# A change to a kernel

A Trainium2 kernel in raw Bass. Each change is traced through the code before it is run; then its result is given, and at the end why.

## The inputs

From the reference program:

~~~python
D_MODEL = 1024
BATCH = 1
SEQ = 256
DEPTH = 1
GRID_W = 64
CTX_LEN = 256
HEAD_DIM = 64
ROPE_THETA = 10000.0
NORM_EPS = 1e-6
Q_BLOCK = 128
DIFF_HEADS = 4
DIFF_V_DIM = 2 * HEAD_DIM
DIFF_WIDTH = DIFF_HEADS * DIFF_V_DIM
GQA_Q_HEADS = 8
GQA_KV_HEADS = 2
GQA_GROUP = GQA_Q_HEADS // GQA_KV_HEADS
GQA_WIDTH = GQA_Q_HEADS * HEAD_DIM
MIX_WIDTH = DIFF_WIDTH + GQA_WIDTH
GQA_KV_WIDTH = GQA_KV_HEADS * HEAD_DIM
IN_COLS = 3 * DIFF_WIDTH + GQA_WIDTH + 2 * GQA_KV_WIDTH
_IN_SPLITS = (DIFF_WIDTH, 2 * DIFF_WIDTH, 3 * DIFF_WIDTH,
              3 * DIFF_WIDTH + GQA_WIDTH, 3 * DIFF_WIDTH + GQA_WIDTH + GQA_KV_WIDTH)
PEER_HEADS = 8
PEER_N_KEYS = 128
PEER_N_EXPERTS = PEER_N_KEYS * PEER_N_KEYS
PEER_QUERY_DIM = 256
PEER_HALF = PEER_QUERY_DIM // 2
PEER_TOPK = 16
PEER_CHUNK = 128
DEPTH_2 = 2
MIX_WIDTH_2 = D_MODEL
FOURIER_WIDTH = MIX_WIDTH_2 // 2
N_HEADS = (MIX_WIDTH_2 - FOURIER_WIDTH) // HEAD_DIM
N_KV_HEADS = 2
KV_GROUP = N_HEADS // N_KV_HEADS
BLOCK = 128
def setup_inputs(seed=0):
    out = dict(first_inputs(seed))
    for name, value in second_inputs(seed + 1).items():
        if name != "x":
            out[name + "_2"] = value
    return out
def setup_inputs(seed=0):
    import zlib
    import numpy as np
    out = dict(_drawn_inputs(seed))
    spreads = {}
    factors = {'norm1_g': 8.0,
     'norm2_g': 8.0,
     'diff_lq1': 8.0,
     'diff_lq2': 3.224,
     'diff_subln_g': 7.713,
     'gqa_q_norm_g': 8.0,
     'gqa_k_norm_g': 8.0,
     'peer_wq': 3.511,
     'peer_subkeys': 3.488,
     'peer_u': 3.946,
     'peer_v': 3.521,
     'norm1_2': 3.694,
     'b_fourier_2': 3.774,
     'q_norm_2': 8.0,
     'k_norm_2': 8.0,
     'sink_2': 8.0,
     'g_fourier_out_2': 6.167,
     'g_attn_out_2': 5.327,
     'norm2_2': 5.524,
     'conv_b_2': 5.462}
    for name, (base, spread) in spreads.items():
        noise = np.random.default_rng([zlib.crc32(name.encode()), seed]).standard_normal(out[name].shape)
        drawn = base * np.exp(spread * noise) if base else spread * noise
        out[name] = __import__('jax').numpy.asarray(drawn.astype(out[name].dtype))
    for name, factor in factors.items():
        out[name] = (out[name] * factor).astype(out[name].dtype)
    return out
~~~

## The kernel

This version passes the check below. Parts that the changes do not touch are left out, as marked.

~~~python
from contextlib import ExitStack
import numpy as np
# ... lines 3 to 8 stand in the diff
AX = mybir.AxisListType
P = 128
D = 1024
S = 256
NC = S // P
KD = D // P
# ... lines 15 to 20 left out
PH = 8
TOPK = 16
NKEY = 128
LAYERS = 2
FF = 2816
FT = FF // P
FW = 512
NEG = -3.0e38
RING = 4
SLOT = 4096
MOD_A = 4
MOD_B = 8
IN1 = 5
OUT1 = 2
B1_SLOTS = MOD_A + IN1 + MOD_B + OUT1
UP = FF // 256
DOWN = (FT + 3) // 4
LAYER_STEPS = 73 + 2 * FT
# ... lines 39 to 44 stand in the diff
CONST = dict(ident=128, c2=16, bmod=48, n1g=8, n2g=8, subg=1, lam=256, gqn=64, gkn=64,
             cos1=128, sin1=128, cos2=128, sin2=128, iota=16, mask=512, dfts=1024, fg=1024)
LPAR = dict(n1=8, n2=8, qn=64, kn=64, sink=8, gmix=8, bf=512, conv=FT * 8)
def offsets(widths):
    out, at = {}, 0
    for name, w in widths.items():
        out[name] = (at, w)
        at += w
    return out, at
CO, CW = offsets(CONST)
# ... lines 55 to 62 stand in the diff
QPAIRS = ((0, 1), (2, 3), (4, 5), (6,), (7,))
PB = (4, 5, 6)
def proj1_by_vector(step):
    b, j = PROJ1[step]
    return (b == 0 and j >= 2) or b == 4
class Chain:
    def __init__(self, eng, sem, passed):
        self.eng, self.sem, self.passed, self.base, self.n = eng, sem, passed, 0, 0
    def run(self, ins, settle=False):
        ins.then_inc(self.sem, 1)
        self.n += 1
        self.eng.wait_ge(self.sem, self.base + self.n)
# ... lines 75 to 79 left out
    def leave(self, trips):
        assert self.n == self.per, f"{self.n} steps, {self.per} declared"
        self.base, self.n = self.start + trips * self.per, 0
def program(nc, x, ctx, const, lpar, b1w, wq, sk, u, v, lw, out):
    with ExitStack() as stack:
        def sb(name, shape, dt=F32):
            return stack.enter_context(nc.sbuf_tensor(name, shape, dt))
# ... lines 87 to 95 stand in the diff
        lp = sb("lp", [P, LW])
        modrow = wqb[:, 0:4, :].rearrange("p a b -> p (a b)").rearrange("p (a b) -> p a b", a=2)
        sm = sb("sm", [P, 512])
        ids_u = sb("ids_u", [P, 2, TOPK], U32)
# ... lines 100 to 112 stand in the diff
                return a.rearrange("p (a b c) -> p a b c", a=shape[0], b=shape[1])
            return a
        def con(name):
            at, w = CO[name]
            return cst[:, at:at + w]
        def lpv(name):
            at, w = LO[name]
            return lp[:, at:at + w]
        ident = con("ident")
        small_at = [0]
        def small(*shape):
            n = int(np.prod(shape))
# ... lines 125 to 131 stand in the diff
        krow = area(48, 4, 640)
        vrow = area(58, 4, 640)
# ... lines 134 to 143 left out
        orow = area(40, NC, 1024)
        oT = area(48, KD, S)
# ... lines 146 to 158 stand in the diff
        kraw2 = area(16, NC, 128)
        qrow2 = area(17, NC, 512)
# ... lines 161 to 164 left out
        qT2 = area(28, 4, S)
        kT2 = area(32, 1, S)
# ... lines 167 to 179 stand in the diff
        modc = small(48, 2)
        scA = small(8, 2)
# ... lines 182 to 198 left out
        wts = sb("wts", [P, 2, TOPK])
        pz = sb("pz", [P, 2, 4])
        sval = sb("sval", [P, 2, TOPK])
# ... lines 202 to 214 stand in the diff
        act_step, dve_step, passed, pool_passed = sem("act_step"), sem("dve_step"), sem("passed"), sem("pool_passed")
        fills = sem("fills")
        silu_exp, silu_ready = sem("silu_exp"), sem("silu_ready")
        mod_used, modrow_out, modcol_done, mod_out, modA_ready = (sem(n) for n in (
            "mod_used", "modrow_out", "modcol_done", "mod_out", "modA_ready"))
        sq_done, var_ready, root_done = sem("sq_done"), sem("var_ready"), sem("root_done")
        rows_ready = sem("rows_ready")
        tile_done, tile_act, tile_dve = sem("tile_done"), sem("tile_act"), sem("tile_dve")
        proj_done, proj_act, proj_dve = sem("proj_done"), sem("proj_act"), sem("proj_dve")
        qk_ready = sem("qk_ready")
        lam_sum, lam_exp = sem("lam_sum"), sem("lam_exp")
        sc_done, mx_ready, exp_done, probs_ready = (sem(n) for n in ("sc_done", "mx_ready", "exp_done", "probs_ready"))
        pt_done, pt_act, pt_dve, pv_done, pv_out = (sem(n) for n in ("pt_done", "pt_act", "pt_dve", "pv_done", "pv_out"))
        gd_ready, gb_done, gb_out = sem("gd_ready"), sem("gb_done"), sem("gb_out")
        wo_done, wo_out = sem("wo_done"), sem("wo_out")
        q_done, q_out, s_done, topk_read = sem("q_done"), sem("q_out"), sem("s_done"), sem("topk_read")
        idu_ready, idv_ready = sem("idu_ready"), sem("idv_ready")
        best_ready, prob_done = sem("best_ready"), sem("prob_done")
        u_in = [sem(f"u_in{i}") for i in range(UR)]
        v_in = [sem(f"v_in{i}") for i in range(VR)]
        u_free, v_free = sem("u_free"), sem("v_free")
# ... lines 236 to 249 stand in the diff
        def lslot(j):
            return ring[:, (B1_SLOTS + j) % RING, :]
        def wait_slot(eng, n):
            eng.wait_ge(slot_in[n % RING], 16 * (n // RING + 1))
        def wait_lslot(eng, l, j):
            n = B1_SLOTS + j
            eng.wait_ge(slot_in[n % RING], l * (16 * LSLOTS // RING) + 16 * (n // RING + 1))
        def tile_free(pe, g, off=0):
            if g >= TB:
                prev = g - TB
                pe.wait_ge(tile_act if prev % 2 == 0 else tile_dve, off + prev // 2 + 1)
        def transposes(pe, g0, tiles, off=0):
            for i, blocks in enumerate(tiles):
                g = g0 + i
                tile_free(pe, g, off)
                for j, b in enumerate(blocks):
                    last = nc.tensor.transpose(ps[:, g % TB, j * P:(j + 1) * P], b, ident)
                last.then_inc(tile_done, 1)
        def leave(eng, ops, g0, parity, off=0):
            for i, parts in enumerate(ops):
                g = g0 + i
                if g % 2 != parity:
                    continue
                eng.wait_ge(tile_done, 2 * off + g + 1)
                for dst, lo, hi, scale, bias in parts:
                    src = ps[:, g % TB, lo:hi]
                    if parity == 0:
                        if bias is not None:
                            last = nc.scalar.activation(dst, src, ACT.Identity, bias=bias, scale=scale)
                        elif scale is not None:
                            last = nc.scalar.activation(dst, src, ACT.Copy, scale=scale)
                        else:
                            last = nc.scalar.activation(dst, src, ACT.Copy)
                    elif bias is not None:
                        last = nc.vector.tensor_scalar(dst, src, scale, bias, ALU.mult, ALU.add)
                    elif scale is not None:
                        last = nc.vector.tensor_scalar(dst, src, scale, None, ALU.mult)
                    else:
                        last = nc.vector.tensor_copy(dst, src)
                last.then_inc(tile_act if parity == 0 else tile_dve, 1)
        def row_tiles(rows, n=NC):
            return [[rows[:, j, k * P:(k + 1) * P] for j in range(n)] for k in range(KD)]
# ... lines 292 to 297 left out
        def ops_o():
            return [[(oT[:, k, :], 0, 256, con("subg") if k < DIFF else None, None)] for k in range(KD)]
        def ops_norm2():
# ... lines 301 to 315 stand in the diff
            act.wait_ge(pt_done, m + 1)
            if m >= 2:
                act.wait_ge(pv_done, m - 1)
            nc.scalar.activation(PT[:, m % 2, 0, :], ps[:, 4, :], ACT.Copy).then_inc(pt_act, 1)
# ... lines 320 to 335 left out
        def _(sp):
            sp.dma_start(cst[:, :], const).then_inc(const_in, 16)
            def b1_used(n):
                if n < MOD_A:
                    sp.wait_ge(mod_used, n + 1)
                elif n < MOD_A + IN1:
                    sp.wait_ge(proj_done, sum(b <= n - MOD_A for b, _ in PROJ1))
                elif n < MOD_A + IN1 + MOD_B:
                    sp.wait_ge(mod_used, n - IN1 + 1)
# ... lines 345 to 362 stand in the diff
                src = lw[l, j, :, 0:w] if isinstance(l, int) else \
                    lw[bass.ds(l, 1), j, :, 0:w].rearrange("a p n -> (a p) n")
                sp.dma_start(ring[:, n % RING, 0:w], src).then_inc(slot_in[n % RING], 16)
            for n in range(B1_SLOTS):
                if n >= RING:
                    b1_used(n - RING)
                w = 2048 if n == MOD_A + 1 else SLOT
# ... lines 370 to 384 stand in the diff
                    l_used(l, j - RING)
                    load_layer(l, j)
                for j in range(RING):
# ... lines 388 to 392 left out
            sp.wait_ge(l_x, LAYERS)
            sp.dma_start(out.rearrange("(c p) d -> p c d", p=P), xr[:, :, :]).then_inc(out_done, 16)
            sp.wait_ge(out_done, 16)
        @block.gpsimd
        def _(pool):
            nc.gpsimd.memset(zero, 0.0).then_inc(fills, 1)
            nc.gpsimd.memset(ones, 1.0).then_inc(fills, 1)
# ... lines 400 to 412 stand in the diff
                if with_u:
# ... lines 414 to 423 left out
            pool.wait_ge(tile_act, (T_ROWS + 4) // 2)
# ... lines 425 to 432 left out
        def _(pe):
# ... lines 434 to 560 left out
            pe.wait_ge(rows_ready, 3)
            transposes(pe, T_NORM2, row_tiles(xn2))
            pe.wait_ge(tile_act, (T_NORM2 + 8) // 2)
# ... lines 564 to 569 left out
            pe.wait_ge(tile_act, (T_ROWS + 4) // 2)
            pe.wait_ge(tile_dve, (T_ROWS + 4) // 2)
            pe.wait_ge(sk_in, 16)
            def keys(h):
# ... lines 574 to 582 left out
                for c in range(NC):
                    for s in range(2):
                        at = (2 * c + s) * NKEY
# ... lines 586 to 590 left out
            def experts(n, c, close=False):
                for k in range(TOPK):
                    pe.wait_ge(diag_ready, 16 * n + k + 1)
# ... lines 594 to 600 stand in the diff
            keys(1)
            with pe.Fori(0, PH - 2) as i:
# ... lines 603 to 613 left out
            last.then_inc(gb_done, 1)
            pe.wait_ge(gb_out, 2)
            with pe.Fori(0, LAYERS) as l:
                off = l * (L_TILES // 2)
                def drained(g):
                    pe.wait_ge(tile_act, off + (T_BASE + g) // 2)
                    pe.wait_ge(tile_dve, off + (T_BASE + g) // 2)
                def group(bank, w, lhs, rhs, n):
# ... lines 622 to 641 stand in the diff
                    tile_free(pe, g, off)
# ... lines 643 to 646 left out
                pe.wait_ge(l_qk, l + 1)
# ... lines 648 to 650 left out
                drained(L_QK + 4)
                def fourier(f):
# ... lines 653 to 669 left out
                    else:
                        pe.wait_ge(l_yfo, 2 * l + 1)
                    wf = lslot(4)[:, 0:2048].rearrange("p (k n) -> p k n", k=4)
                    group(5, 512, lambda k: yT[:, k, c * P:(c + 1) * P], lambda k: wf[:, k, :], 4).then_inc(l_yf, 1)
# ... lines 674 to 694 left out
                for m in range(8):
# ... lines 696 to 700 left out
                    for g in range(2):
                        for kc in range(NC):
                            at = (2 * g + kc) * P
# ... lines 704 to 707 left out
                    if m >= 1:
# ... lines 709 to 751 stand in the diff
            act.dma_start(xr[:, :, :], x.rearrange("(c p) d -> p c d", p=P)).then_inc(x_in, 16)
            act.dma_start(ctxr, ctx.rearrange("(c p) d -> p c d", p=P)).then_inc(ctx_in, 16)
# ... lines 754 to 765 left out
            def mod_row_out(i, bank):
# ... lines 767 to 769 left out
                nc.scalar.activation(modrow[0:2, i % 2, :], ps[0:2, bank, :], ACT.Copy).then_inc(modrow_out, 1)
# ... lines 771 to 780 left out
            for step, (b, j) in enumerate(PROJ1):
                if proj1_by_vector(step):
                    continue
                act.wait_ge(proj_done, step + 1)
                src = ps[:, PB[step % 3], :]
                if b == 0:
                    nc.scalar.activation(krow[:, j, 0:512], src, ACT.Copy).then_inc(proj_act, 1)
# ... lines 788 to 840 left out
            def diagonals(n, c):
                act.wait_ge(w_ready, n + 1)
                for k in range(TOPK):
                    act.wait_ge(v_free, 16 * n + k - 3 + VR)
# ... lines 845 to 873 left out
            with act.Fori(0, LAYERS) as l:
                off = l * (L_TILES // 2)
                chain.enter(l, 7)
                act.wait_ge(l_par, l + 1)
# ... lines 878 to 888 stand in the diff
                            nc.scalar.activation(kraw2[:, c, :], src[:, 0:128], ACT.Copy)
                            nc.scalar.activation(vrow2[:, c, :], src[:, 128:256], ACT.Copy).then_inc(lproj_out, 1)
                        else:
                            nc.scalar.activation(urow[:, c, :], src, ACT.Copy).then_inc(lproj_out, 1)
                    if b == 1:
# ... lines 894 to 899 stand in the diff
                for m in range(8):
# ... lines 901 to 908 left out
                    last.then_inc(l_exp, 1)
# ... lines 910 to 915 stand in the diff
                    nc.scalar.activation(PT2[:, m % 2, :], ps[:, 6 + m % 2, :], ACT.Copy).then_inc(l_pto, 1)
                act.wait_ge(l_pvo, l * 8 + 8)
                for c in range(NC):
                    for half in range(2):
# ... lines 920 to 923 left out
                            last.then_inc(sq_done, 1)
# ... lines 925 to 953 stand in the diff
            chain = Chain(dve, dve_step, passed)
# ... lines 955 to 986 left out
            dve.sem_inc(u_free, UR)
            dve.sem_inc(v_free, VR)
# ... lines 989 to 1019 left out
            for step, (b, j) in enumerate(PROJ1):
# ... lines 1021 to 1025 left out
                dst = krow[:, j, 0:512] if b == 0 else qrow[:, j - 2, 0:512]
# ... lines 1027 to 1105 left out
            def gated(row, banks, call0):
                for i, (c, n, bank) in enumerate(banks):
                    dst = xr[:, c, n * 512:(n + 1) * 512]
# ... lines 1109 to 1120 left out
            last.then_inc(rows_ready, 1)
# ... lines 1122 to 1129 left out
            def topk(n, h, c):
# ... lines 1131 to 1150 left out
                V.scalar_tensor_tensor(ids_u[:, c, :], pick[:, 0, :], float(NKEY), pick[:, 1, :], ALU.mult, ALU.add)\
                    .then_inc(idu_ready, 1)
# ... lines 1153 to 1159 stand in the diff
                        dve.wait_ge(idu_ready, n + 1)
                        if not (isinstance(n, int) and n < 2):
                            dve.wait_ge(v_free, 16 * (n - 1) + VR)
                        V.tensor_copy(ids_v[:, c, :], ids_u[:, c, :]).then_inc(idv_ready, 1)
                dve.wait_ge(u_free, 16 * n + 16 + UR)
                dve.sem_inc(dots_ready, 1)
# ... lines 1166 to 1189 left out
            dve.wait_ge(gb_done, 2)
            V.tensor_copy(g2b.rearrange("p (b n) -> p b n", b=2), ps[:, 2:4, :]).then_inc(gb_out, 1)
            dve.wait_ge(gb_out, 2)
            dve.wait_ge(v_free, 16 * STAGES + VR)
# ... lines 1194 to 1203 left out
            with dve.Fori(0, LAYERS) as l:
                off = l * (L_TILES // 2)
                chain.enter(l, LAYER_STEPS)
                V.tensor_copy(lp[:, :], lps[:, bass.ds(l, 1), :].rearrange("p a n -> p (a n)")).then_inc(l_par, 1)
                def normed(call):
# ... lines 1209 to 1211 left out
                    for c in range(NC):
                        last = V.tensor_scalar(xnl[:, c, :], xr[:, c, :], rstd[:, c:c + 1], None, ALU.mult)
# ... lines 1214 to 1224 stand in the diff
                    run(V.tensor_tensor(r3, r3, rstd[:, r0:r0 + nh].unsqueeze(2).broadcast_to([P, nh, HD]), ALU.mult))
                    run(V.tensor_tensor(r3, r3, lpv(gain).unsqueeze(1).broadcast_to([P, nh, HD]), ALU.mult))
# ... lines 1227 to 1231 left out
                last.then_inc(l_qk, 1)
                leave(dve, ops_at(), T_BASE + L_AT, 1, off)
                leave(dve, ops_lqk(), T_BASE + L_QK, 1, off)
                def lrows(m):
# ... lines 1236 to 1241 left out
                    if m in (4, 6):
                        n = m // 2 - 2
                        dve.wait_ge(l_yf, 2 * l + n + 1)
                        V.tensor_tensor(mixr[:, n, 0:512], ps[:, 5, :], lpv("bf"), ALU.add).then_inc(l_yfo, 1)
# ... lines 1246 to 1261 left out
                for m in range(8):
                    dve.wait_ge(l_exp, l * 8 + m + 1)
                    if m >= 2:
                        dve.wait_ge(l_pvo, l * 8 + m - 1)
                    run(V.tensor_tensor(rz[:, m % 2, :], zs[:, m % 2, :], zk[:, m % 2, :], ALU.add))
# ... lines 1267 to 1272 stand in the diff
                dve.wait_ge(sq_done, l * 4 + 8)
                variance(4, FW)
                newton(4, l * 4 + 8)
                for c in range(NC):
                    for half in range(2):
# ... lines 1278 to 1295 stand in the diff
                        dve.wait_ge(up_mid, l * 2 * FT + 2 * ft + t + 1)
                        cx = conv[:, ft % 2, t, :]
                        hx = ps[:, 2 * (ft % 2) + t, 0:S]
                        run(V.scalar_tensor_tensor(cx[:, 1:S], hx[:, 0:S - 1], cv[:, ft, 4 * t:4 * t + 1], cx[:, 1:S],
# ... lines 1300 to 1310 stand in the diff
                dve.wait_ge(dn_out, 4 * l + 4)
                dve.sem_inc(l_x, 1)
# ... lines 1313 to 1329 left out
def kernel(**inp):
# ... lines 1331 to 1337 left out
    def rows(vec):
        return np.broadcast_to(vec.reshape(1, -1), (P, vec.size))
    def ktiles(w):
        return w.reshape(-1, P, w.shape[1]).transpose(1, 0, 2).reshape(P, -1)
# ... lines 1342 to 1344 left out
    def swap_heads(m, axis):
        shape = m.shape
        m = np.moveaxis(m, axis, 0)
        rest = m.shape[1:]
# ... lines 1349 to 1356 left out
    const = dict(
        ident=np.eye(P, dtype=np.float32),
# ... lines 1359 to 1375 left out
    sk = np.ascontiguousarray(a["peer_subkeys"][0].reshape(2 * PH, NKEY, P).transpose(2, 0, 1).reshape(P, -1))
    lw, lpar = [], []
    for l in range(LAYERS):
# ... lines 1379 to 1381 left out
        up, down = a["w_up_2"][l], a["w_down_2"][l]
        s = [ktiles(swap_heads(w2[:, FW:FW + 512], 1)), ktiles(w2[:, FW + 512:]), ktiles(w2[:, 0:FW])]
        s.append(np.concatenate([ktiles(cd), ktiles(-sd)], axis=1))
# ... lines 1385 to 1392 stand in the diff
        taps = np.concatenate([cw, cb[None]], axis=0).reshape(4, 2, FT, P).transpose(3, 2, 1, 0).reshape(P, -1)
        lpar.append(np.concatenate([
# ... lines 1395 to 1407 left out
~~~

## The check

Each version is built for the chip and then run in the instruction-level simulator with its race detector on. The run must end, and the outputs must be finite and agree with the reference within bounds. A version can fail by a data race, a semaphore race, a deadlock, NaN or inf, wrong values, a read of memory that it has not written, or a refusal by the build. The simulator fills memory that was never written with NaN and refuses most reads of bytes that still belong to an earlier tile. The race detector takes semaphore waits and drains, with what follows from them, as order. Queue order serves between TensorE's matmuls and transposes, except in the row-tile case below; on another engine it does not order a compute instruction's write after an earlier compute instruction's read, whatever the distance. It also counts as data races, when nothing orders them, two engines on one PSUM bank and 32-partition quadrant, reads included; two matmuls from different row tiles of one tiling mode into one bank and quadrant; and two Pool instructions in which different Q7 cores both read or both write the same 16 partitions, the cores being counted from each operand's start partition. A wait on an engine's compute instruction covers its earlier compute instructions. Most reads of SBUF or PSUM bytes last written under another tensor's name are refused, padding included.

## Change 1, to the kernel above

~~~diff
--- before.py
+++ after.py
@@ -3,6 +3,7 @@
 import concourse.bass as bass
 from concourse import mybir
 F32 = mybir.dt.float32
+F32R = mybir.dt.float32r
 U32 = mybir.dt.uint32
 ALU = mybir.AluOpType
 ACT = mybir.ActivationFunctionType
@@ -39,6 +40,18 @@
 LSLOTS = 3 + 1 + 1 + 2 + UP + DOWN
 assert LSLOTS % RING == 0
 HALF_SLOTS = (1, 4, LSLOTS - 1)
+PIECE = 1024
+PIECES = 3
+SPLIT = [(0, 4), (1, 2), (2, 4), (5, 4), (6, 4)] + [(7 + j, 4) for j in range(UP)] \
+    + [(7 + UP + j, min(4, FT - 4 * j)) for j in range(DOWN)]
+PIECE_AT = [(j, q) for j, n in SPLIT for q in range(n)]
+PL = len(PIECE_AT)
+def slot_end(j):
+    return sum(n for i, n in SPLIT if i <= j)
+P_O, P_UP, P_DOWN = slot_end(2), slot_end(6), slot_end(6 + UP)
+assert PL % PIECES == 0
+S_NORM1, S_MIX, S_NORM2 = 0, 8, 16
+S_TILES = 24
 UR = 8
 VR = 8
 STAGES = NC * PH
@@ -55,8 +68,8 @@
 LO, LW = offsets(LPAR)
 T_NORM1, T_QK, T_O, T_NORM2, T_ROWS = 0, 8, 18, 26, 34
 T_BASE = 38
-L_NORM1, L_AT, L_QK, L_MIX, L_NORM2 = 0, 8, 12, 16, 24
-L_TILES = 32
+L_AT, L_QK = 0, 4
+L_TILES = 8
 TB = 4
 PROJ1 = ([(0, j) for j in range(4)] + [(1, j) for j in range(4)] + [(2, j) for j in (2, 3)]
          + [(3, j) for j in range(4)] + [(4, j) for j in (2, 3)])
@@ -87,9 +100,12 @@
         def sem(name):
             return stack.enter_context(nc.semaphore(name))
         ring = sb("ring", [P, RING, SLOT])
-        arena = sb("arena", [P, 20 * 1024])
+        with nc.sbuf_tensor("arena", [P, 82 * 256], F32) as arena, nc.sbuf_tensor("hT", [P, KD, S], F32) as hT:
+            pass
+        arena_r = sb("arena_r", [P, 82 * 256], F32R)
+        hH = sb("hH", [P, KD, S], F32R)
+        skb = sb("skb", [P, 2 * PH * NKEY])
         xr = sb("xr", [P, NC, D])
-        hT = sb("hT", [P, KD, S])
         wqb = sb("wqb", [P, KD, 256])
         cst = sb("cst", [P, CW])
         lps = sb("lps", [P, LAYERS, LW])
@@ -100,13 +116,11 @@
         ids_v = sb("ids_v", [P, 2, TOPK], U32)
         pos = sb("pos", [P, 2, TOPK], U32)
         sidx = sb("sidx", [P, 2, TOPK], U32)
-        wk = sb("wk", [P, 1280])
-        qTs = sb("qTs", [P, 2, S])
-        diag = sb("diag", [P, 4, P])
+        wk = sb("wk", [P, 2 * P])
         ps = stack.enter_context(nc.psum_tensor("ps", [P, 8, 512], F32))
-        def area(kb, *shape):
+        def area(kb, *shape, of=arena):
             n = int(np.prod(shape))
-            a = arena[:, kb * 256:kb * 256 + n]
+            a = of[:, kb * 256:kb * 256 + n]
             if len(shape) == 2:
                 return a.rearrange("p (a b) -> p a b", a=shape[0])
             if len(shape) == 3:
@@ -125,7 +139,7 @@
             a = sm[:, small_at[0]:small_at[0] + n]
             small_at[0] += n
             return a.rearrange("p (a b) -> p a b", a=shape[0]) if len(shape) == 2 else a
-        ctxr = area(0, NC, D)
+        ctxr = skb[:, :].rearrange("p (c d) -> p c d", c=NC)
         xn1 = area(8, 4, D)
         hT1 = area(24, KD, 512)
         qrow = area(40, NC, 1024)
@@ -146,13 +160,14 @@
         g1b = area(68, D)
         diag1 = area(72, 8, P)
         xn2 = area(0, NC, D)
-        urows = area(0, UR, D)
-        vrows = area(32, VR, D)
+        row_ring = [ring[:, (B1_SLOTS + i) % RING, j * D:(j + 1) * D] for i in range(RING) for j in range(SLOT // D)]
+        urows, vrows = row_ring[0:UR], row_ring[UR:UR + VR]
+        diag = area(58, 4, P)
+        qTs = area(60, 2, S)
         hrow = area(64, NC, D)
-        skT = area(72, 2 * PH, NKEY)
+        skT = skb[:, :].rearrange("p (h n) -> p h n", n=NKEY)
         g2b = area(0, D)
         diag2 = area(4, 8, P)
-        xf = area(8, NC, D)
         xnl = area(0, NC, D)
         urow = area(8, NC, FW)
         qraw2 = area(12, NC, 512)
@@ -167,13 +182,18 @@
         AT = area(33, 4, 512)
         yT = area(41, 4, S)
         mixr = area(45, NC, 1024)
-        mixT = area(53, KD, S)
-        S2 = area(61, 2, 512)
-        E2 = area(65, 2, 512)
-        PT2 = area(69, 2, 512)
-        actT = area(0, FT, S)
-        conv = area(22, 2, 2, S)
-        sig = area(26, 2, S)
+        mixH = area(28, KD, S, of=arena_r)
+        mixL = area(36, KD, S, of=arena_r)
+        S2 = area(0, 2, 512)
+        E2 = area(4, 2, 512)
+        PT2 = area(8, 2, 512)
+        hL = area(44, KD, S, of=arena_r)
+        actH = area(0, FT, S, of=arena_r)
+        actL = area(22, FT, S, of=arena_r)
+        conv = area(52, 2, 2, S)
+        sig = area(56, 2, S)
+        wH = [area(58 + 8 * i, PIECE, of=arena_r) for i in range(PIECES)]
+        wL = [area(62 + 8 * i, PIECE, of=arena_r) for i in range(PIECES)]
         junk = area(28, D)
         silu = small(8, 2)
         sil2 = small(8, 2)
@@ -202,13 +222,13 @@
         sif = sb("sif", [P, 2, TOPK])
         posf = sb("posf", [P, 2, TOPK])
         pick = sb("pick", [P, 2, TOPK])
-        repl = wk[:, 0:256]
-        cand = wk[:, 256:512]
-        hot = wk[:, 512:1024]
-        zero = wk[:, 1024:1152]
-        ones = wk[:, 1152:1280]
+        hot = area(76, 512)
+        repl = area(78, 256)
+        cand = area(79, 256)
+        zero = wk[:, 0:P]
+        ones = wk[:, P:2 * P]
         rope_t = [area(26, 512), area(28, 512)]
-        rope_t2 = [area(73, 512), area(75, 512)]
+        rope_t2 = [area(53, 512), area(55, 512)]
         const_in, x_in, ctx_in, lpar_in, sk_in, wq_in = (sem(n) for n in (
             "const_in", "x_in", "ctx_in", "lpar_in", "sk_in", "wq_in"))
         slot_in = [sem(f"slot_in{i}") for i in range(RING)]
@@ -236,14 +256,16 @@
         dots_ready, gelu_done, w_ready = sem("dots_ready"), sem("gelu_done"), sem("w_ready")
         diag_ready = sem("diag_ready")
         x_final = sem("x_final")
-        l_rows, lproj_done, lproj_out, l_qk, l_u = (sem(n) for n in ("l_rows", "lproj_done", "lproj_out", "l_qk", "l_u"))
+        l_rows, lproj_out, l_qk = (sem(n) for n in ("l_rows", "lproj_out", "l_qk"))
+        w_hi, w_lo, piece_used = sem("w_hi"), sem("w_lo"), sem("piece_used")
+        stile_done, hi_out, lo_out = sem("stile_done"), sem("hi_out"), sem("lo_out")
+        act_prod, act_hi = sem("act_prod"), sem("act_hi")
         l_sc, l_masked, l_mx, l_exp, l_pt, l_pto, l_pv, l_pvo = (sem(n) for n in (
             "l_sc", "l_masked", "l_mx", "l_exp", "l_pt", "l_pto", "l_pv", "l_pvo"))
         yt_done, yt_out = sem("yt_done"), sem("yt_out")
-        l_yf, l_yfo, l_mix, l_o, l_oo, l_x = (sem(n) for n in ("l_yf", "l_yfo", "l_mix", "l_o", "l_oo", "l_x"))
-        up_done, up_mid, up_conv, silu_done, act_ready = (sem(n) for n in (
-            "up_done", "up_mid", "up_conv", "silu_done", "act_ready"))
-        dn_used, dn_out, l_par, out_done = sem("dn_used"), sem("dn_out"), sem("l_par"), sem("out_done")
+        l_yf, l_yfo, l_mix, l_oo, l_x = (sem(n) for n in ("l_yf", "l_yfo", "l_mix", "l_oo", "l_x"))
+        up_mid, up_conv, silu_done, act_ready = (sem(n) for n in ("up_mid", "up_conv", "silu_done", "act_ready"))
+        dn_out, l_par, out_done = sem("dn_out"), sem("l_par"), sem("out_done")
         block = stack.enter_context(nc.Block())
         def slot(n):
             return ring[:, n % RING, :].rearrange("p (k n) -> p k n", k=KD)
@@ -301,15 +323,36 @@
             return [[(hT[:, k, :], 0, 256, sc2[:, k:k + 1], modc[:, 24 + k, 0:1])] for k in range(KD)]
         def ops_rows():
             return [[(hrow[:, t // 2, (t % 2) * 512:(t % 2) * 512 + 512], 0, 512, None, None)] for t in range(4)]
-        def ops_lnorm(name):
-            return [[(hT[:, k, :], 0, 256, lpv(name)[:, k:k + 1], None)] for k in range(KD)]
         def ops_lqk():
             return ([[(kT2[:, 0, :], 0, 256, None, None), (qT2[:, 0, :], 256, 512, None, None)]]
                     + [[(qT2[:, k, :], 0, 256, None, None)] for k in range(1, 4)])
         def ops_at():
             return [[(AT[:, k, :], 0, 512, None, None)] for k in range(4)]
-        def ops_mix():
-            return [[(mixT[:, k, :], 0, 256, lpv("gmix")[:, k:k + 1], None)] for k in range(KD)]
+        def piece_raw(p):
+            j, q = PIECE_AT[p]
+            return lslot(j)[:, q * PIECE:(q + 1) * PIECE]
+        def weight_high(act, l, *pieces):
+            for p in pieces:
+                j, q = PIECE_AT[p]
+                if q == 0:
+                    wait_lslot(act, l, j)
+                if p >= PIECES:
+                    act.wait_ge(piece_used, l * PL + p - PIECES + 1)
+                nc.scalar.activation(wH[p % PIECES], piece_raw(p), ACT.Copy).then_inc(w_hi, 1)
+        def weight_rest(dve, l, *pieces):
+            for p in pieces:
+                dve.wait_ge(w_hi, l * PL + p + 1)
+                nc.vector.tensor_tensor(wL[p % PIECES], piece_raw(p), wH[p % PIECES].bitcast(F32), ALU.subtract)\
+                    .then_inc(w_lo, 1)
+        def tiles_high(act, l, g0, dst, gain):
+            for k in range(KD):
+                act.wait_ge(stile_done, l * S_TILES + g0 + k + 1)
+                nc.scalar.activation(dst[:, k, :], ps[:, k % TB, 0:S], ACT.Copy, scale=gain[:, k:k + 1]).then_inc(hi_out, 1)
+        def tiles_rest(dve, l, g0, dst, high, gain):
+            for k in range(KD):
+                dve.wait_ge(hi_out, l * S_TILES + g0 + k + 1)
+                nc.vector.scalar_tensor_tensor(dst[:, k, :], ps[:, k % TB, 0:S], gain[:, k:k + 1],
+                                               high[:, k, :].bitcast(F32), ALU.mult, ALU.subtract).then_inc(lo_out, 1)
         def units():
             return [(c, t) for c in range(NC) for t in range(8)]
         def act_pt(act, m):
@@ -345,18 +388,12 @@
                 else:
                     sp.wait_ge(wo_done, NC * (n - (B1_SLOTS - OUT1) + 1))
             def l_used(l, j):
-                if j < 3:
-                    sp.wait_ge(lproj_done, l * 6 + 2 * (j + 1))
-                elif j == 3:
+                if j == 3:
                     sp.wait_ge(yt_done, l * 4 + 4)
                 elif j == 4:
                     sp.wait_ge(l_yf, l * 2 + 2)
-                elif j < 7:
-                    sp.wait_ge(l_o, l * 4 + 2 * (j - 4))
-                elif j < 7 + UP:
-                    sp.wait_ge(up_done, l * (2 * FT) + 4 * (j - 6))
                 else:
-                    sp.wait_ge(dn_used, l * DOWN + (j - 6 - UP))
+                    sp.wait_ge(w_lo, l * PL + slot_end(j))
             def load_layer(l, j):
                 n = B1_SLOTS + j
                 w = 2048 if j in HALF_SLOTS else SLOT
@@ -370,15 +407,16 @@
                 sp.dma_start(ring[:, n % RING, 0:w], b1w[n, :, 0:w]).then_inc(slot_in[n % RING], 16)
             sp.wait_ge(modcol_done, MOD_A + MOD_B)
             sp.dma_start(wqb[:, :, :], wq[0, :, :].rearrange("p (k n) -> p k n", k=KD)).then_inc(wq_in, 16)
-            sp.wait_ge(tile_act, T_O // 2)
-            sp.wait_ge(gb_done, 1)
-            sp.dma_start(skT, sk.rearrange("p (h n) -> p h n", n=NKEY)).then_inc(sk_in, 16)
+            sp.wait_ge(rows_ready, 1)
+            sp.dma_start(skb[:, :], sk).then_inc(sk_in, 16)
             with sp.Fori(1, PH) as h:
                 sp.wait_ge(q_done, h)
                 sp.dma_start(wqb[:, :, :], wq[bass.ds(h, 1), :, :].rearrange("a p (k n) -> (a p) k n", k=KD))\
                     .then_inc(wq_in, 16)
+            sp.wait_ge(v_free, 16 * STAGES + VR - 8)
             for j in range(RING):
-                b1_used(B1_SLOTS - RING + j)
+                if j == 2:
+                    sp.wait_ge(v_free, 16 * STAGES + VR)
                 load_layer(0, j)
             with sp.Fori(0, LAYERS - 1) as l:
                 for j in range(RING, LSLOTS):
@@ -400,13 +438,13 @@
             def gather_u(n, c, k):
                 pool.wait_ge(u_free, 16 * n + k + 1)
                 pool.sem_inc(pool_passed, 1)
-                pool.indirect_dma_start(urows[:, k % UR, :], None, u,
+                pool.indirect_dma_start(urows[k % UR], None, u,
                                         bass.IndirectOffsetOnAxis(ap=ids_u[:, c, k:k + 1], axis=0))\
                     .then_inc(u_in[k % UR], 16)
             def gather_v(n, c, k):
                 pool.wait_ge(v_free, 16 * n + k + 1)
                 pool.sem_inc(pool_passed, 1)
-                pool.indirect_dma_start(vrows[:, k % VR, :], None, v,
+                pool.indirect_dma_start(vrows[k % VR], None, v,
                                         bass.IndirectOffsetOnAxis(ap=ids_v[:, c, k:k + 1], axis=0))\
                     .then_inc(v_in[k % VR], 16)
             def stage(n, c, with_u=True, with_v=True):
@@ -594,7 +632,7 @@
                     pe.wait_ge(v_in[k % VR], 32 * n + 16 * (k // VR) + 16)
                     for b in range(2):
                         last = nc.tensor.matmul(ps[:, 4 + 2 * c + b, :], diag[:, k % 4, :],
-                                                vrows[:, k % VR, b * 512:(b + 1) * 512], start=False,
+                                                vrows[k % VR][:, b * 512:(b + 1) * 512], start=False,
                                                 stop=(close and k == TOPK - 1), skip_group_check=True)
                     last.then_inc(v_free, 1)
             keys(0)
@@ -622,20 +660,36 @@
                     for k in range(n):
                         last = nc.tensor.matmul(ps[:, bank, 0:w], lhs(k), rhs(k), start=(k == 0), stop=(k == n - 1))
                     return last
+                def split_tiles(g0, rows):
+                    for k in range(KD):
+                        g = g0 + k
+                        if g % KD >= TB:
+                            pe.wait_ge(lo_out, l * S_TILES + g - TB + 1)
+                        for c in range(NC):
+                            last = nc.tensor.transpose(ps[:, k % TB, c * P:(c + 1) * P], rows[:, c, k * P:(k + 1) * P], ident)
+                        last.then_inc(stile_done, 1)
+                    pe.wait_ge(lo_out, l * S_TILES + g0 + KD)
+                def products(p, triples):
+                    pe.wait_ge(w_lo, l * PL + p + 1)
+                    for dst, ah, al, cols_, first, end in triples:
+                        nc.tensor.matmul(dst, ah, wH[p % PIECES][:, cols_], start=first, stop=False, skip_group_check=True)
+                        nc.tensor.matmul(dst, ah, wL[p % PIECES][:, cols_], start=False, stop=False, skip_group_check=True)
+                        last = nc.tensor.matmul(dst, al, wH[p % PIECES][:, cols_], start=False, stop=end,
+                                                skip_group_check=True)
+                    last.then_inc(piece_used, 1)
+                def rows_by(p0, w, banks, high, rest):
+                    kp = PIECE // w
+                    for q in range(KD // kp):
+                        products(p0 + q, [
+                            (ps[:, banks[c], 0:w], high[:, q * kp + kk, c * P:(c + 1) * P],
+                             rest[:, q * kp + kk, c * P:(c + 1) * P], slice(kk * w, (kk + 1) * w),
+                             q + kk == 0, q * kp + kk == KD - 1) for c in range(NC) for kk in range(kp)])
                 pe.wait_ge(l_rows, 2 * l + 1)
-                transposes(pe, T_BASE + L_NORM1, row_tiles(xnl), off)
-                drained(L_NORM1 + 8)
-                for b in range(3):
-                    wait_lslot(pe, l, b)
-                    w = 256 if b == 1 else 512
-                    src = lslot(b)[:, 0:KD * w].rearrange("p (k n) -> p k n", k=KD)
-                    for c in range(NC):
-                        step = 2 * b + c
-                        if step >= 3:
-                            pe.wait_ge(lproj_out, l * 6 + step - 2)
-                        last = group(4 + step % 3, w, lambda k: hT[:, k, c * P:(c + 1) * P],
-                                     lambda k: src[:, k, :], KD)
-                        last.then_inc(lproj_done, 1)
+                split_tiles(S_NORM1, xnl)
+                rows_by(0, 512, (4, 5), hH, hL)
+                rows_by(4, 256, (6, 7), hH, hL)
+                pe.wait_ge(lproj_out, l * 6 + 2)
+                rows_by(6, 512, (4, 5), hH, hL)
                 pe.wait_ge(lproj_out, l * 6 + 6)
                 for f in range(4):
                     g = T_BASE + L_AT + f
@@ -709,43 +763,31 @@
                         lvalues(m - 1)
                 lvalues(7)
                 pe.wait_ge(l_mix, l + 1)
-                transposes(pe, T_BASE + L_MIX, row_tiles(mixr), off)
-                drained(L_MIX + 8)
+                split_tiles(S_MIX, mixr)
                 for n in range(2):
-                    wait_lslot(pe, l, 5 + n)
-                    src = lslot(5 + n).rearrange("p (k n) -> p k n", k=KD)
-                    for c in range(NC):
-                        last = group(4 + 2 * n + c, 512, lambda k: mixT[:, k, c * P:(c + 1) * P],
-                                     lambda k: src[:, k, :], KD)
-                        last.then_inc(l_o, 1)
+                    rows_by(P_O + 4 * n, 512, (4 + 2 * n, 5 + 2 * n), mixH, mixL)
                 pe.wait_ge(l_rows, 2 * l + 2)
-                transposes(pe, T_BASE + L_NORM2, row_tiles(xnl), off)
-                drained(L_NORM2 + 8)
-                for j in range(UP):
-                    wait_lslot(pe, l, 7 + j)
-                    src = lslot(7 + j).rearrange("p (k t n) -> p k t n", k=KD, t=2)
-                    for i in range(2):
-                        ft = 2 * j + i
-                        if ft >= 2:
-                            pe.wait_ge(up_conv, l * 2 * FT + 2 * (ft - 2) + 2)
-                        for t in range(2):
-                            for k in range(KD):
-                                last = nc.tensor.matmul(ps[:, 2 * (ft % 2) + t, 0:S], src[:, k, t, i * P:(i + 1) * P],
-                                                        hT[:, k, :], start=(k == 0), stop=(k == KD - 1))
-                            last.then_inc(up_done, 1)
+                split_tiles(S_NORM2, xnl)
+                for ft in range(FT):
+                    if ft >= 2:
+                        pe.wait_ge(up_conv, l * 2 * FT + 2 * (ft - 2) + 2)
+                    for t in range(2):
+                        p = P_UP + 2 * ft + t
+                        pe.wait_ge(w_lo, l * PL + p + 1)
+                        dst = ps[:, 2 * (ft % 2) + t, 0:S]
+                        for k in range(KD):
+                            high = wH[p % PIECES][:, k * P:(k + 1) * P]
+                            nc.tensor.matmul(dst, high, hH[:, k, :], start=(k == 0), stop=False)
+                            nc.tensor.matmul(dst, high, hL[:, k, :], start=False, stop=False)
+                            last = nc.tensor.matmul(dst, wL[p % PIECES][:, k * P:(k + 1) * P], hH[:, k, :], start=False,
+                                                    stop=(k == KD - 1))
+                        last.then_inc(piece_used, 1)
                 pe.wait_ge(l_oo, 4 * l + 4)
-                for j in range(DOWN):
-                    wait_lslot(pe, l, 7 + UP + j)
-                    src = lslot(7 + UP + j).rearrange("p (k n) -> p k n", k=4)
-                    for kk in range(min(4, FT - 4 * j)):
-                        k = 4 * j + kk
-                        pe.wait_ge(act_ready, l * FT + k + 1)
-                        for c in range(NC):
-                            for n in range(2):
-                                last = nc.tensor.matmul(ps[:, 4 + 2 * n + c, :], actT[:, k, c * P:(c + 1) * P],
-                                                        src[:, kk, n * 512:(n + 1) * 512], start=(k == 0),
-                                                        stop=(k == FT - 1), skip_group_check=True)
-                    last.then_inc(dn_used, 1)
+                for k in range(FT):
+                    pe.wait_ge(act_ready, l * FT + k + 1)
+                    products(P_DOWN + k, [
+                        (ps[:, 4 + 2 * n + c, :], actH[:, k, c * P:(c + 1) * P], actL[:, k, c * P:(c + 1) * P],
+                         slice(n * 512, (n + 1) * 512), k == 0, k == FT - 1) for c in range(NC) for n in range(2)])
                 pe.wait_ge(dn_out, 4 * l + 4)
         @block.scalar
         def _(act):
@@ -878,11 +920,15 @@
                 squares(xr, ss, 0)
                 act.sem_inc(sq_done, 1)
                 roots(2, l * 4 + 6)
-                leave(act, ops_lnorm("n1"), T_BASE + L_NORM1, 0, off)
+                weight_high(act, l, 0)
+                tiles_high(act, l, S_NORM1, hH, lpv("n1"))
+                weight_high(act, l, 1, 2, 3, 4)
                 for b in range(3):
+                    if b == 1:
+                        weight_high(act, l, 5, 6, 7)
+                    act.wait_ge(piece_used, l * PL + slot_end(b))
                     for c in range(NC):
-                        act.wait_ge(lproj_done, l * 6 + 2 * b + c + 1)
-                        src = ps[:, 4 + (2 * b + c) % 3, :]
+                        src = ps[:, 4 + (2 * b + c) % 4, :]
                         if b == 0:
                             nc.scalar.activation(qraw2[:, c, :], src, ACT.Copy).then_inc(lproj_out, 1)
                         elif b == 1:
@@ -894,6 +940,7 @@
                         act.wait_ge(lproj_out, l * 6 + 4)
                         nc.scalar.activation(sqk2, kraw2, ACT.Square)
                         nc.scalar.activation(sqq2, qraw2, ACT.Square).then_inc(sq_done, 1)
+                        weight_high(act, l, 8, 9)
                         roots(20, l * 4 + 7)
                 leave(act, ops_at(), T_BASE + L_AT, 0, off)
                 leave(act, ops_lqk(), T_BASE + L_QK, 0, off)
@@ -910,6 +957,8 @@
                     if m < 4:
                         act.wait_ge(yt_done, l * 4 + m + 1)
                         nc.scalar.activation(yT[:, m, :], ps[:, 5, 0:S], ACT.Copy).then_inc(yt_out, 1)
+                    if m < 3:
+                        weight_high(act, l, P_O + m)
                     act.wait_ge(l_pt, l * 8 + m + 1)
                     if m >= 2:
                         act.wait_ge(l_pv, l * 8 + m - 1)
@@ -925,29 +974,41 @@
                         else:
                             chain.run(last)
                 roots(4, l * 4 + 8)
-                leave(act, ops_mix(), T_BASE + L_MIX, 0, off)
+                tiles_high(act, l, S_MIX, mixH, lpv("gmix"))
+                weight_high(act, l, *range(P_O + 3, P_UP + 2))
                 act.wait_ge(l_oo, 4 * l + 4)
                 squares(xr, ss, 0)
                 act.sem_inc(sq_done, 1)
                 roots(2, l * 4 + 9)
-                leave(act, ops_lnorm("n2"), T_BASE + L_NORM2, 0, off)
+                tiles_high(act, l, S_NORM2, hH, lpv("n2"))
+                weight_high(act, l, P_UP + 2)
                 cv = lpv("conv").rearrange("p (f n) -> p f n", n=8)
                 def gate(ft):
                     act.wait_ge(up_conv, l * 2 * FT + 2 * ft + 2)
                     if ft >= 2:
                         act.wait_ge(act_ready, l * FT + ft - 1)
                     nc.scalar.activation(sig[:, ft % 2, :], conv[:, ft % 2, 0, :], ACT.Silu).then_inc(silu_done, 1)
+                def act_high(ft):
+                    act.wait_ge(act_prod, l * FT + ft + 1)
+                    nc.scalar.activation(actH[:, ft, :], sig[:, ft % 2, :], ACT.Copy).then_inc(act_hi, 1)
                 for ft in range(FT):
                     for t in range(2):
-                        act.wait_ge(up_done, l * 2 * FT + 2 * ft + t + 1)
+                        p = P_UP + 2 * ft + t
+                        act.wait_ge(piece_used, l * PL + p + 1)
                         if ft >= 2 and t == 0:
-                            act.wait_ge(act_ready, l * FT + ft - 1)
+                            act.wait_ge(act_prod, l * FT + ft - 1)
                         nc.scalar.activation(conv[:, ft % 2, t, :], ps[:, 2 * (ft % 2) + t, 0:S], ACT.Identity,
                                              bias=cv[:, ft, 4 * t + 3:4 * t + 4], scale=cv[:, ft, 4 * t + 1:4 * t + 2])\
                             .then_inc(up_mid, 1)
+                        weight_high(act, l, p + PIECES)
+                    if ft >= 2:
+                        act_high(ft - 2)
                     if ft >= 1:
                         gate(ft - 1)
+                act_high(FT - 2)
                 gate(FT - 1)
+                act_high(FT - 1)
+                weight_high(act, l, *range(P_DOWN + PIECES, PL))
                 chain.leave(LAYERS)
         @block.vector
         def _(dve):
@@ -1153,7 +1214,7 @@
             def products(n, c):
                 for k in range(TOPK):
                     dve.wait_ge(u_in[k % UR], 32 * n + 16 * (k // UR) + 16)
-                    V.tensor_tensor_reduce(out=urows[:, k % UR, :], in0=urows[:, k % UR, :], in1=hrow[:, c, :],
+                    V.tensor_tensor_reduce(out=urows[k % UR], in0=urows[k % UR], in1=hrow[:, c, :],
                                            scale=1.0, scalar=0.0, op0=ALU.mult, op1=ALU.add,
                                            accum_out=dots[:, c, k:k + 1]).then_inc(u_free, 1)
                     if k == 12:
@@ -1214,11 +1275,14 @@
                     last.then_inc(l_rows, 1)
                 normed(6)
                 dve.wait_ge(l_par, l + 1)
-                leave(dve, ops_lnorm("n1"), T_BASE + L_NORM1, 1, off)
+                weight_rest(dve, l, 0)
+                tiles_rest(dve, l, S_NORM1, hL, hH, lpv("n1"))
+                weight_rest(dve, l, *range(1, P_O - 2))
                 dve.wait_ge(sq_done, l * 4 + 7)
                 run(V.tensor_reduce(ss[:, 0:16], sqq2.rearrange("p c (h d) -> p (c h) d", d=HD), AX.X, ALU.add))
                 run(V.tensor_reduce(ss[:, 16:20], sqk2.rearrange("p c (h d) -> p (c h) d", d=HD), AX.X, ALU.add))
                 variance(20, HD)
+                weight_rest(dve, l, P_O - 2, P_O - 1)
                 newton(20, l * 4 + 7)
                 for raw, r0, nh, gain in ((qraw2, 0, 16, "qn"), (kraw2, 16, 4, "kn")):
                     r3 = raw.rearrange("p c (h d) -> p (c h) d", d=HD)
@@ -1267,6 +1331,8 @@
                     run(V.reciprocal(rz[:, m % 2, :], rz[:, m % 2, :]))
                     if m + 2 < 8:
                         lmax(m + 2)
+                    if m < 3:
+                        weight_rest(dve, l, P_O + m)
                     if m >= 1:
                         lrows(m - 1)
                 lrows(7)
@@ -1278,18 +1344,26 @@
                         mv = mixr[:, c, half * 512:(half + 1) * 512]
                         last = V.tensor_scalar(mv, mv, rstd[:, 2 * c + half:2 * c + half + 1], None, ALU.mult)
                 last.then_inc(l_mix, 1)
-                leave(dve, ops_mix(), T_BASE + L_MIX, 1, off)
+                tiles_rest(dve, l, S_MIX, mixL, mixH, lpv("gmix"))
+                weight_rest(dve, l, *range(P_O + 3, P_UP))
                 for i in range(4):
-                    dve.wait_ge(l_o, 4 * l + i + 1)
+                    if i % 2 == 0:
+                        dve.wait_ge(piece_used, l * PL + P_O + 4 + 2 * i)
                     dst = xr[:, i % 2, (i // 2) * 512:(i // 2 + 1) * 512]
                     V.tensor_tensor(dst, dst, ps[:, 4 + i, :], ALU.add).then_inc(l_oo, 1)
+                weight_rest(dve, l, P_UP, P_UP + 1)
                 dve.wait_ge(l_oo, 4 * l + 4)
                 normed(9)
-                leave(dve, ops_lnorm("n2"), T_BASE + L_NORM2, 1, off)
+                tiles_rest(dve, l, S_NORM2, hL, hH, lpv("n2"))
+                weight_rest(dve, l, P_UP + 2)
                 cv = lpv("conv").rearrange("p (f n) -> p f n", n=8)
                 def gated_value(ft):
                     dve.wait_ge(silu_done, l * FT + ft + 1)
-                    V.tensor_tensor(actT[:, ft, :], sig[:, ft % 2, :], conv[:, ft % 2, 1, :], ALU.mult)\
+                    V.tensor_tensor(sig[:, ft % 2, :], sig[:, ft % 2, :], conv[:, ft % 2, 1, :], ALU.mult)\
+                        .then_inc(act_prod, 1)
+                def act_rest(ft):
+                    dve.wait_ge(act_hi, l * FT + ft + 1)
+                    V.tensor_tensor(actL[:, ft, :], sig[:, ft % 2, :], actH[:, ft, :].bitcast(F32), ALU.subtract)\
                         .then_inc(act_ready, 1)
                 for ft in range(FT):
                     for t in range(2):
@@ -1300,11 +1374,17 @@
                                                    ALU.mult, ALU.add))
                         V.scalar_tensor_tensor(cx[:, 0:S - 1], hx[:, 1:S], cv[:, ft, 4 * t + 2:4 * t + 3], cx[:, 0:S - 1],
                                                ALU.mult, ALU.add).then_inc(up_conv, 1)
+                        weight_rest(dve, l, P_UP + 2 * ft + t + PIECES)
                     dve.wait_ge(up_conv, l * 2 * FT + 2 * ft + 2)
+                    if ft >= 2:
+                        act_rest(ft - 2)
                     if ft >= 1:
                         gated_value(ft - 1)
+                act_rest(FT - 2)
                 gated_value(FT - 1)
-                dve.wait_ge(dn_used, (l + 1) * DOWN)
+                act_rest(FT - 1)
+                weight_rest(dve, l, *range(P_DOWN + PIECES, PL))
+                dve.wait_ge(piece_used, (l + 1) * PL)
                 for i in range(4):
                     dst = xr[:, i % 2, (i // 2) * 512:(i // 2 + 1) * 512]
                     V.tensor_tensor(dst, dst, ps[:, 4 + i, :], ALU.add).then_inc(dn_out, 1)
@@ -1385,8 +1465,8 @@
         s.append(ktiles(a["w_fourier_2"][l]))
         s += [ktiles(wo[:, i * 512:(i + 1) * 512]) for i in range(2)]
         for j in range(UP):
-            pair = np.stack([up[:, j * 256:(j + 1) * 256], up[:, FF + j * 256:FF + (j + 1) * 256]], axis=1)
-            s.append(ktiles(pair.reshape(D, 512)))
+            s.append(np.concatenate([ktiles(up[:, at:at + P]) for i in range(2) for at in
+                                     (j * 256 + i * P, FF + j * 256 + i * P)], axis=1))
         s += [ktiles(down[j * 512:(j + 1) * 512]) for j in range(DOWN)]
         lw.append(np.stack([slot_of(m) for m in s]))
         cw, cb = a["conv_w_2"][l], a["conv_b_2"][l]
~~~

### Trace

1. Inventory, in diff order.
- F32R is imported.
- Constants PIECE=1024, PIECES=3, SPLIT, PL, P_O, P_UP, P_DOWN and S_* are added. L_TILES falls 32 to 8, with L_AT=0 and L_QK=4.
- `arena` (82 KiB) and `hT` are opened and closed at once; `arena_r` and `hH` (F32R) follow; `skb` is new; `wk` shrinks.
- `ctxr` and `skT` view `skb`. `urows`/`vrows` move into `ring`; `diag`, `qTs`, `hot`, `repl`, `cand` move into arena.
- Layer buffers are re-placed. High/low halves mixH/L, hH/hL, actH/L, wH/wL appear.
- Semaphores w_hi, w_lo, piece_used, stile_done, hi_out, lo_out, act_prod and act_hi replace lproj_done, l_o, up_done and dn_used.
- SP waits change. Gathers use the row lists. PE forms three products per piece. ACT makes highs, DVE makes rests. The host repacks up weights.

2. Counts. SPLIT gives 4+2+4+4+4+44+22 = 84 = PL, divisible by 3. P_O=10, P_UP=18, P_DOWN=62. UP=11, DOWN=6, LSLOTS=24. Slot 1 holds 2048 elements, two pieces; slot 23 holds min(4, 22-20)=2 pieces, also 2048. No piece reads past a half-loaded slot.

3. Space. Bytes per partition: ring 65536, arena_r 83968, hH, skb, xr, wqb 8192 each, cst 3681*4=14724, lps 6784, lp 3392, sm 2048, wk 1024: 210244. Four id tiles add 512; wts, sval, sif, posf, pick and pz add 672: 211428. The Trainium skill's SBUF page leaves about 208 KiB. That leaves about 1,400 B, and lines 182 to 198 may hold more tiles of 128 B. The hunks grow the visible sum by 2048 B net. The total cannot be closed from the printed lines; nothing printed exceeds the limit.

4. Aliasing. Is any byte read under one name after a write under the other? Closing `arena` and `hT` before equal-sized `arena_r` and `hH` puts them on the same bytes. hH is filled by `tiles_high` for all 8 k before PE reads it, and hT is read only before the layers. In a layer: hL 44-52 is written whole by `tiles_rest`, read by the projections, then yT 41-45 and mixr 45-53 are written afresh under arena. mixH 28-36 and mixL 36-44 are whole before use. actH 0-22 and actL 22-44 are written per ft. Layer 1 then writes xnl 0-8, urow 8-12, qraw2 and qT2 under arena before reading them. conv 52-56, sig 56-58 and rope 53-57 are arena only; wH/wL 58-82 are arena_r only in the layers. Each printed read has a same-name write.

5. Ring rows. B1_SLOTS=19, so urows take slots 3,0 and vrows 1,2. These held b1 weights 15 to 18. Could a gather land on unread weights? Pool waits `tile_act, (T_ROWS + 4) // 2`, behind norm2, which follows the modulation and output products on PE; closed. Reload: `v_free, 16 * STAGES + VR - 8` is 256, of which 8 are the initial increment, so 248 expert products are complete, past 240. The last stage's diagonals need w_ready, which needs the last dots, so u rows are free. Slots 1,2 wait for 264, every v product. Closed.

6. skb. The key DMA waits `rows_ready, 1`. PE waits for 3 at norm2, so the first increment is naturally the norm1 rows that consume ctxr; the increments between are left out. Other reads of ctxr are not printed.

7. Split tiles. PE writes bank k%4; ACT reads after stile_done, DVE after hi_out, PE reuses after lo_out of tile g-4. For k=4 at layer 1: lo_out ≥ 24+4-4+1=25, tile 0. The end waits lo_out for all 8. No two engines share a bank without one of these waits between them. DVE has one PSUM input and one SBUF input, legal.

8. Old tiles. Layer 0 g=38 uses bank 2 and waits tile_act ≥ 18; layer 1 waits 4+18=22, which is layer 0's tile 42. `drained(L_QK + 4)` gives off+23=(38+8)/2+off. Consistent.

9. Projection order. ACT: 0, tiles, 1-4, with 4 waiting piece_used 2. It waits 4, copies banks 4,5, then 5,6,7; 7 waits 5, which needs w_lo 5, provided. It waits 6, copies banks 6,7, squares, then 8,9; 9 waits 7, needing w_lo 7, inside DVE's range(1,8). DVE does `variance` before 8,9 and roots follows ACT's 9, so no cycle. PE returns to banks 4,5 after lproj_out 2. With w=512 a piece holds two k, first only at q=kk=0, end at 7; with w=256 four k.

10. Attention and output. Pieces 10-12 go in m=0..2; slot 5 loads once w_lo ≥ 6. After mix tiles ACT does 13-19, DVE 13-17; DVE's waits are 14 and 18, each met from w_lo 14 and 18. Slot 7 loads after yt_done, slot 8 after l_yf, both earlier. S2 0-4, E2 4-8 and PT2 8-12 overwrite xnl and urow, whose PE reads precede l_sc and l_pt. normed(9) overwrites S2/E2 after l_oo. No cycle.

11. Up phase. Does sig get overwritten early? gate(ft) waits act_ready ≥ ft-1, that is act_rest(ft-2), which waited act_hi, so ACT's own earlier read is covered. conv reuse waits act_prod ≥ ft-1, which follows silu_done, covering both readers. At ft=10: ACT does conv, pieces p+3, act_high(8), gate(9); DVE does act_rest(8), gated_value(9). act_high(8) needs act_prod 9, from DVE's iteration 9. Tail: act_high(20), gate(21) on act_ready 20, act_high(21), matched on DVE. Pieces reach 64 in the loop, then 65-83. Chain steps stay 2*FT here.

12. Down. Before `products`, PE waits act_ready k+1, which implies actH too; bank 4+2n+c agrees with DVE's `ps[:, 4 + i, :]`. Host up pieces order (i, gate/value) agrees with P_UP+2*ft+t.

13. Weight ring reuse. wH[p%3] waits piece_used p-2; DVE's wL write waits w_hi, inheriting that. For p<3 in layer 1, l_par follows `piece_used, (l + 1) * PL`. Slot reload waits w_lo, after both raw readers. For layer 0, l_par follows the full v_free, so diag, qTs and hrow are dead.

14. Values. Each F32R operand is produced by an F32R-typed write; the rest subtracts that rounded value, and high·high, high·low, low·high are summed. Only low·low is lost. The Trainium skill does not say what shapes float32r needs beyond forcing all column groups; no operand looks illegal.

15. Weighing. No printed line produces a race, cycle or stale read. The riskiest new access is the gather and expert rows in `ring`; their reload is closed by `sp.wait_ge(v_free, 16 * STAGES + VR - 8)` for the u rows and `sp.wait_ge(v_free, 16 * STAGES + VR)` for the v rows. Residual doubt is SBUF space and builder rules for float32r. A pass is forecast.

Verdict before the run: it passes the check (chance of passing: 77 in 100).

### Result

The version passed the check.

## Why change 1 passed

A near version failed with a data race:

~~~text
RaceCondition: Single-core race (core 0)
WRITE(arena) without proper synchronization with prior op READ(arena_r) which is PE instruction #1471, but this WRITE is only synchronized with PE instructions through #1460.
Prior Instruction I-2624 :  PE Matmult out=[dt.float32@ps_set+2560:[[4096, 128], [1, 512]]] in=[dt.float32r@arena_r_set+18432:[[20992, 128], [1, 512]], dt.float32r@hH_set+896:[[2048, 128], [1, 128]]] start_tensor_calc=False stop_tensor_calc=False tile_size=(128, 128) tile_position=(0, 0) 
[cut]
~~~

From that version to this one:

~~~diff
--- before.py
+++ after.py
@@ -229,5 +229,5 @@
         ones = wk[:, P:2 * P]
         rope_t = [area(26, 512), area(28, 512)]
-        rope_t2 = [area(73, 512), area(75, 512)]
+        rope_t2 = [area(53, 512), area(55, 512)]
         const_in, x_in, ctx_in, lpar_in, sk_in, wq_in = (sem(n) for n in (
             "const_in", "x_in", "ctx_in", "lpar_in", "sk_in", "wq_in"))
~~~

The easiest break is a scratch buffer placed over a weight half that PE is still reading. `wL[1]` spans 70–74 KiB and `wH[2]` spans 74–78. The near version's `rope_t2`, at 73 and 75, covered 73–77.

Its message reads `arena_r_set+18432`, which is 72–74 KiB: the second half of `wL[1]`. Output offset 2560 is bank 5, and `hH_set+896` is k=3, c=1. That fits piece 7 (7 % 3 = 1), multiplied in `rows_by(6, 512, (4, 5), hH, hL)`. The same shape in piece 1 is older.

Before rope, DVE's newest printed order on PE comes through `weight_rest(dve, l, P_O - 2, P_O - 1)`. For piece 9, ACT waited `piece_used` 7, so only pieces 0 to 6 are known finished. If #1460 ends piece 6, the named read is the 11th of piece 7's 12 matmuls, #1471. The writer is cut off and the rope lines are left out; it is likely a DVE write of `rope_t2[0]`.

`rope_t2 = [area(53, 512), area(55, 512)]` occupies 53–57, above `hL` (44–52) and below `wH[0]` at 58. Within the layers, among the printed buffers, it shares only with `conv` and `sig`, idle until the up phase. The rule, that a write needs a wait after an earlier read on another engine, comes from the message and the check.

The trace in hindsight. Step 4 decided it, with "conv 52-56, sig 56-58 and rope 53-57 are arena only" beside "wH/wL 58-82", but it gave the placement one clause and tested no PE read against it. Step 9 had the number that makes the old place unsafe, "9 waits 7", and used it only against a cycle. Step 15 named the ring gathers as the riskiest access; the near run points to the rope scratch instead.

Steps 3 and 6 rested on left-out lines; step 4's shared bytes were an assumption about the allocator, which the message's arena/arena_r conflict supports. The pass settles step 3's space and step 14's float32r operands for the build and simulator; a chip run is not run.

To carry over. When split weight buffers take over arena space, compare each surviving scratch buffer's byte range with them, and check which piece's matmuls the scratch writer has really waited for, not merely which pieces have been prepared.
